# A change to a kernel

A Trainium2 kernel in raw Bass. Each change is traced through the code before it is run; then its result is given, and at the end why.

## The inputs

From the reference program:

~~~python
D_MODEL = 1024
BATCH = 1
SEQ = 256
DEPTH = 2
DEC_BATCH = 8
DEC_SEQ = 1
PAST_LEN = 2048
PAGE_SIZE = 128
N_RET_LAYERS = (DEPTH + 1) // 2
N_HG_LAYERS = DEPTH // 2
RET_HEADS = 4
RET_DK = D_MODEL // RET_HEADS
RET_DV = 2 * D_MODEL // RET_HEADS
RET_QK = RET_HEADS * RET_DK
RET_V = RET_HEADS * RET_DV
HG_EXPAND = 128
HG_HEADS = D_MODEL // HG_EXPAND
HG_DK = HG_EXPAND
HG_DV = D_MODEL // HG_HEADS
HG_W = HG_HEADS * HG_DK
D_FF = 2816
N_EXPERTS = 8
TOP_K = 2
D_FF_EXPERT = 3584
CHUNK = 64
ROPE_THETA = 10000.0
NORM_EPS = 1e-6
GN_EPS = 1e-5
kernel_name = "retnet_hgrn2_hybrid_moe_step"
F32 = jnp.float32
_drawn_inputs = setup_inputs
def setup_inputs(seed: int = 0) -> dict:
    key = jax.random.key(seed)
    ks = jax.random.split(key, 24)
    nrm = lambda k, shape, s: jax.random.normal(k, shape, F32) * s
    d = D_MODEL
    return {
        "x_prompt": nrm(ks[0], (BATCH, SEQ, d), 1.0),
        "x_sample": nrm(ks[1], (DEC_BATCH, DEC_SEQ, d), 1.0),
        "state_retention": nrm(ks[2], (N_RET_LAYERS, DEC_BATCH, RET_HEADS, RET_DK, RET_DV), 0.1),
        "state_hgrn": nrm(ks[3], (N_HG_LAYERS, DEC_BATCH, HG_HEADS, HG_DK, HG_DV), 0.5),
        "norm_mix_g": 1.0 + nrm(ks[4], (DEPTH, d), 0.02),
        "norm_ffn_g": 1.0 + nrm(ks[5], (DEPTH, d), 0.02),
        "final_norm_g": 1.0 + nrm(ks[6], (d,), 0.02),
        "ret_w_in": nrm(ks[7], (N_RET_LAYERS, d, 2 * RET_QK + 2 * RET_V), d ** -0.5),
        "ret_gn_g": 1.0 + nrm(ks[8], (N_RET_LAYERS, RET_V), 0.02),
        "ret_w_out": nrm(ks[9], (N_RET_LAYERS, RET_V, d), RET_V ** -0.5),
        "hg_w_in": nrm(ks[10], (N_HG_LAYERS, d, 4 * HG_W), d ** -0.5),
        "hg_lb_param": 1.0 + nrm(ks[11], (DEPTH, HG_W), 0.1),
        "hg_norm_g": 1.0 + nrm(ks[12], (N_HG_LAYERS, HG_HEADS * HG_DV), 0.02),
        "hg_w_out": nrm(ks[13], (N_HG_LAYERS, HG_HEADS * HG_DV, d), (HG_HEADS * HG_DV) ** -0.5),
        "ffn_w_gate": nrm(ks[14], (N_RET_LAYERS, d, D_FF), d ** -0.5),
        "ffn_w_up": nrm(ks[15], (N_RET_LAYERS, d, D_FF), d ** -0.5),
        "ffn_w_down": nrm(ks[16], (N_RET_LAYERS, D_FF, d), D_FF ** -0.5),
        "moe_router": nrm(ks[17], (N_HG_LAYERS, d, N_EXPERTS), d ** -0.5),
        "moe_w_gate": nrm(ks[18], (N_HG_LAYERS, N_EXPERTS, d, D_FF_EXPERT), d ** -0.5),
        "moe_w_up": nrm(ks[19], (N_HG_LAYERS, N_EXPERTS, d, D_FF_EXPERT), d ** -0.5),
        "moe_w_down": nrm(ks[20], (N_HG_LAYERS, N_EXPERTS, D_FF_EXPERT, d), D_FF_EXPERT ** -0.5),
    }
def setup_inputs(seed=0):
    import zlib
    import numpy as np
    out = dict(_drawn_inputs(seed))
    spreads = {}
    factors = {}
    for name, (base, spread) in spreads.items():
        noise = np.random.default_rng([zlib.crc32(name.encode()), seed]).standard_normal(out[name].shape)
        drawn = base * np.exp(spread * noise) if base else spread * noise
        out[name] = __import__('jax').numpy.asarray(drawn.astype(out[name].dtype))
    for name, factor in factors.items():
        out[name] = (out[name] * factor).astype(out[name].dtype)
    return out
~~~

## The kernel

This version passes the check below. Parts that the changes do not touch are left out, as marked.

~~~python
from contextlib import ExitStack
import numpy as np
import concourse.bass as bass
from concourse import mybir
ALU = mybir.AluOpType
ACT = mybir.ActivationFunctionType
F32 = mybir.dt.float32
F32R = mybir.dt.float32r
I32 = mybir.dt.int32
U32 = mybir.dt.uint32
AX = mybir.AxisListType
P = 128
D = 1024
KD = D // P
NP_ = 256
NS = 8
NT = NP_ + NS
PAST = 2048
RH, RDK, RDV = 4, 256, 512
# ... lines 20 to 22 left out
NE, FE = 8, 3584
C = 96
ROUNDS = -(-NT // C)
# ... lines 26 to 28 left out
PIECE = 4096
RING = 7
DRING = 3
N_SLOT = 3
HI_SLOT = 4
# ... lines 34 to 42 left out
HSLOTS = 3
AHEAD = 2
CONST = {}
# ... lines 46 to 49 left out
    CONST[_n] = (_at, _at + _w)
    _at += _w
NCONST = _at
FIRST = CONST["cos"][0]
def constants():
    c = np.zeros((P, NCONST), np.float32)
    def put(name, v):
        a, b = CONST[name]
        c[:v.shape[0], a:b] = v.reshape(v.shape[0], -1)
# ... lines 59 to 65 left out
    lg = np.log1p(-np.exp2(-5.0 - np.arange(RH)))
    s, t = np.arange(P)[:, None], np.arange(P)[None, :]
    scale = RDK ** -0.5
# ... lines 69 to 74 left out
    for st in range(2):
# ... lines 76 to 85 left out
    put("mean_gn", np.full((P, P), 1.0 / RDV, f))
    put("ones", np.ones((P, P), f))
    put("col_gn", np.broadcast_to(np.eye(8) / RDV, (P, 8, 8)).astype(f))
# ... lines 89 to 95 stand in the diff
    put("valid", va)
    put("reset", np.broadcast_to((np.arange(NP_) % CHUNK != 0), (P, NP_)).astype(f))
    lv = np.zeros((P, 7, P), f)
    for l in range(7):
        m = 1 << l
        lv[:, l] = (s // (2 * m) == t // (2 * m)) & (s % (2 * m) < m) & (t % (2 * m) >= m)
    put("lvl", lv)
    put("eps", np.broadcast_to(np.array([NEPS, GEPS]), (P, 2)).astype(f))
# ... lines 104 to 109 stand in the diff
PAIRS = NS * RH // 2
PAIR_TILE = [8 + 12 * p // 5 for p in range(PAIRS)]
# ... lines 112 to 122 left out
def fills():
    order = []
    add = order.append
# ... lines 126 to 131 left out
    def tile(kind, i):
        nonlocal n
        add(((kind, i), n % 4))
        n += 1
# ... lines 136 to 172 left out
        tile("wo", i)
# ... lines 174 to 178 left out
        tile("fd", i)
# ... lines 180 to 184 left out
    for t in range(16):
# ... lines 186 to 191 left out
        for p in products_after(t):
            for j in range(2 if p == 2 else 4):
                add(((("kt", j) if p == 1 else ("cr", j) if p == 2 else ("lv", max(p - 2, 0), j)), 4 + j))
        if t == 12:
# ... lines 196 to 214 stand in the diff
        assert name not in out
        out[name] = (b, count[b])
        count[b] += 1
    return out, count
def hybrid_step(nc, ins, outs):
    FILL, BANKS = fills()
    with ExitStack() as ctx:
        def sb(name, shape, dt=F32, scope=ctx):
            return scope.enter_context(nc.sbuf_tensor(name, shape, dt))
        def sem(name):
            return ctx.enter_context(nc.semaphore(name))
        cst = sb("cst", [P, NCONST])
        vec = sb("vec", [P, NVEC])
        lbt = sb("lbt", [P, 8, 8])
        small = sb("small", [P, 320])
        with ExitStack() as mixers:
            ring = sb("ring", [P, RING * PIECE], scope=mixers)
            x_mem = sb("xT", [P, KD * NT], scope=mixers)
            arena = sb("arena", [P, 14256], scope=mixers)
            h_mem = sb("hT", [P, KD * NT], scope=mixers)
            std = sb("std", [P, NT], scope=mixers)
            rstd = sb("rstd", [P, NT], scope=mixers)
# ... lines 237 to 256 left out
        earena = sb("expert_arena", [P, 9776])
        ps = ctx.enter_context(nc.psum_tensor("ps", [P, 8, 512], F32))
        def piece(s):
            return ring[:, s * PIECE:(s + 1) * PIECE]
        def cc(name):
            a, b = CONST[name]
            return cst[:, a:b]
        ident, ones = cc("ident"), cc("ones")
# ... lines 265 to 270 left out
        lvl = cc("lvl").bitcast(I32).rearrange("p (l m) -> p l m", l=7)
        eps_n, eps_g = cc("eps")[:, 0:1], cc("eps")[:, 1:2]
        def part(tensor, a, *shape):
            n = int(np.prod(shape))
            v = tensor[:, a:a + n]
            if len(shape) == 2:
                return v.rearrange("p (a b) -> p a b", a=shape[0])
            if len(shape) == 3:
                return v.rearrange("p (a b c) -> p a b c", a=shape[0], b=shape[1])
            return v
        xT = part(x_mem, 0, KD, NT)
        hT = part(h_mem, 0, KD, NT)
        scratch = (HI_SLOT + 1) * PIECE
# ... lines 284 to 320 left out
        hsq = part(arena, 2112, 8, NT)
        hk = part(arena, 4224, 8, NT)
        hgt = part(arena, 6336, 8, NT)
        bcum = part(arena, 8448, 8, NP_)
        i_tok = part(arena, 10496, 2, D)
# ... lines 326 to 332 stand in the diff
        osq = part(arena, 0, 8, NT)
# ... lines 334 to 344 stand in the diff
        y_out = cst[:, CONST["rowsel"][0]:CONST["rowsel"][1]]
        xe_hi = part(xe_parts, 0, 8, C)
        xe_lo = part(xe_parts, 8 * C, 8, C)
# ... lines 348 to 372 stand in the diff
        ya = part(ring, 0, 3, D)
        yb = part(ring, 3072, 3, D)
        yf = part(ring, 6144, 3, D)
# ... lines 376 to 391 left out
        squares = sem("squares")
        h_ready = sem("h_ready")
# ... lines 394 to 403 left out
        fw_lo_ok = sem("dense_weights_low")
        fw_used = sem("dense_weights_used")
# ... lines 406 to 412 stand in the diff
        unit_s = [sem(f"unit_state_in{j}") for j in range(UNITS)]
        unit_pe = sem("pair_multiplied")
# ... lines 415 to 424 left out
        hs_store = sem("hgrn_state_stored")
        hu_in = [sem(f"hunit_state_in{j}") for j in range(HUNITS)]
        hu_decayed = sem("hunit_decayed")
        hu_out = [sem(f"hunit_stored{j}") for j in range(HUNITS)]
        rt_in = sem("router_loaded")
        e_ok = sem("softmax_exp")
        mask_ok = sem("choice_ready")
        route_ok = sem("rounds_ready")
        rows_ok = sem("output_rows_ready")
        sel_ok = sem("selection_ready")
        x_scattered = sem("x_rows_scattered")
        x_row_in = sem("expert_x_rows_in")
        xg_full = sem("gathered")
        xe_hi_ok = sem("expert_x_high")
        xe_ok = sem("expert_x_low")
# ... lines 440 to 446 left out
        w_used = sem("expert_weights_used")
# ... lines 448 to 451 left out
        all_stored = sem("all_y_stored")
# ... lines 453 to 457 left out
        def bank(name, parts=P):
            return ps[0:parts, FILL[name][0], :]
        def filled(eng, name):
            b, k = FILL[name]
            eng.wait_ge(bank_full[b], k + 1)
        def frees(ins, name):
            ins.then_inc(bank_free[FILL[name][0]], 1)
        def freed(eng, name):
            b, k = FILL[name]
            eng.wait_ge(bank_free[b], k + 1)
# ... lines 468 to 525 left out
        for a, kind in enumerate(("hf", "hq", "hi", "hg")):
# ... lines 527 to 590 left out
        def bank_t(z):
            return ps[:, 6 + z, 0:4 * C].rearrange("p (a s) -> p a s", a=4)
# ... lines 593 to 597 left out
        hg_pout = outs["hg_p"][0, 0].rearrange("h d e -> d h e")
# ... lines 599 to 602 left out
        def _(sp):
            sp.wait_ge(s_x, 32)
            for n, (name, loads) in enumerate(dense):
                if n >= DRING:
                    consumed(sp, LAST_BLOCK[dense[n - DRING][0]])
                for j, (src, k, w) in enumerate(loads):
                    dst = piece(n % DRING)[:, j * k * w:(j + 1) * k * w].rearrange("p (k n) -> p k n", k=k)
# ... lines 610 to 615 left out
            def reused(e, t):
# ... lines 617 to 619 left out
                sp.wait_ge(w_used, e * NHALF + (2 * prev + 2 + HSLOTS))
            def load_piece(e, t):
                kind, c, z = EXPERT[t]
                sp.dma_start(moe_dest(kind, c, t), moe_source(e, kind, c, z)).then_inc(moe_arrived[t % RING], 16)
            def load_rows(i):
                sp.dma_start(x_row[0:C, :], y_scr[bass.ds(i * C, C), :]).then_inc(x_row_in, 16)
            for t in range(EP):
                if t == X_AT:
# ... lines 628 to 634 stand in the diff
                    for j in range(2):
                        sp.wait_ge(hu_out[j], 16 * len(range(j, HH, HUNITS)))
                elif t < RING:
                    filled(sp, LAST_READ[MOE_SLOT[t]])
                    if MOE_SLOT[t] == N_SLOT:
                        sp.wait_ge(hu_out[2], 16 * len(range(2, HH, HUNITS)))
# ... lines 641 to 653 left out
            rounds = sp.value_load(nri[0:1, 0:1], min_val=1, max_val=ROUNDS)
# ... lines 655 to 659 left out
        def _(pool):
# ... lines 661 to 696 left out
            for h in range(HH):
                freed(pool, ("ib", 1, h))
# ... lines 699 to 706 stand in the diff
                for w in range(2):
                    pool.indirect_dma_start(y_scr[:, :], bass.IndirectOffsetOnAxis(ap=rowi[0:m, w, t:t + 1], axis=0),
                                            h_tok[0:m, t, :], None).then_inc(x_scattered, 16)
            pool.wait_ge(all_stored, 1)
# ... lines 711 to 717 left out
        def _(act):
            A = nc.scalar
            steps = [0]
            def link(i):
                steps[0] += 1
                i.then_inc(act_step, 1)
                act.wait_ge(act_step, steps[0])
            act.dma_start(x_in[:, 0:2, :], ins["x_prompt"][0].rearrange("(t p) d -> p t d", p=P)).then_inc(s_x, 16)
            act.dma_start(x_in[0:NS, 2, :], ins["x_sample"].rearrange("b s d -> (b s) d")).then_inc(s_x, 16)
            act.dma_start(cst[:, 0:FIRST], ins["consts"][:, 0:FIRST]).then_inc(s_c, 16)
            for src, r, n in ((ins["norm_mix_g"].rearrange("l (k p) -> (l k) p", p=P), VEC["mix"], 16),
                              (ins["norm_ffn_g"].rearrange("l (k p) -> (l k) p", p=P), VEC["ffn"], 16),
                              (ins["ret_gn_g"].rearrange("l (k p) -> (l k) p", p=P), VEC["gn"], 16),
                              (ins["hg_norm_g"].rearrange("l (k p) -> (l k) p", p=P), VEC["hgn"], 8),
# ... lines 732 to 747 stand in the diff
            def gain(n, c):
                for k in (2 * c, 2 * c + 1):
                    A.activation(h_full[:, k, :], xT[:, k, :], ACT.Copy,
                                 scale=vec[:, GAIN[n] + k:GAIN[n] + k + 1]).then_inc(x_gain_ok, 1)
            def split_norm(n, hi):
                gain(n, 3)
                for c in range(4):
                    act.wait_ge(h_full_ok, 4 * n + c + 1)
                    A.copy(hi[:, 2 * c:2 * c + 2, :], h_full[:, 2 * c:2 * c + 2, :]).then_inc(h_hi_ok, 1)
# ... lines 757 to 891 left out
            for t in range(16):
# ... lines 893 to 917 left out
                if t == 12:
# ... lines 919 to 922 left out
                    freed(act, ("itr", 8))
                    for j in range(2):
# ... lines 925 to 960 stand in the diff
            def high(i, g):
# ... lines 962 to 964 left out
                act.wait_ge(w_used, i * NHALF + (g + 1))
                A.copy(half_hi(g), half_raw(g)).then_inc(w_hi_ok, 1)
            def x_high(i, z):
                act.wait_ge(xg_full, i * 2 + (z + 1))
                A.copy(xe_hi[:, 4 * z:4 * z + 4, :], bank_t(1 - z)).then_inc(xe_hi_ok, 1)
            def hidden_high(i, c, z):
# ... lines 971 to 977 stand in the diff
                A.copy(y_out[0:C, :], ps[0:C, 4:6, :].rearrange("p a n -> p (a n)")).then_inc(y_free, 1)
                act.wait_ge(y_free, i + 1)
                act.dma_start(y_scr[bass.ds(i * C, C), :], y_out[0:C, :]).then_inc(y_store, 16)
            with act.Fori(0, rounds) as r:
                with act.Fori(0, NE) as e:
                    i = r * NE + e
                    for g in range(NHALF):
# ... lines 985 to 997 left out
                        if g == AFTER_T3:
                            hidden_high(i, 3, 0)
                            x_high(i + 1, 0)
                        if g == AFTER_XB:
# ... lines 1002 to 1008 stand in the diff
                A.activation(ysq[0:m, :], yf[0:m, t, :], ACT.Square, accum_out=fsum[0:m, t:t + 1]).then_inc(fin_sq, 1)
# ... lines 1010 to 1012 left out
            for t in range(3):
# ... lines 1014 to 1016 left out
                else:
# ... lines 1018 to 1023 stand in the diff
                act.wait_ge(unit_out[s_], 16 * len(range(s_, NS * RH, UNITS)))
        @block.vector
        def _(dve):
            V = nc.vector
            steps = [0]
            def link(i):
                steps[0] += 1
                i.then_inc(dve_step, 1)
                dve.wait_ge(dve_step, steps[0])
# ... lines 1033 to 1045 left out
            def bounds():
                link(V.tensor_tensor(lbt[:, 0, :], a0, a1, ALU.max))
                link(V.tensor_tensor(lbt[:, 1, :], a0, lbt[:, 0, :], ALU.subtract))
                V.tensor_tensor(lbt[:, 2, :], a1, lbt[:, 0, :], ALU.subtract).then_inc(lb_in, 1)
# ... lines 1050 to 1052 left out
                link(V.tensor_tensor(lbt[:, 1, :], lbt[:, 1, :], lbt[:, 4, :], ALU.mult))
                link(V.tensor_tensor(lbt[:, 2, :], lbt[:, 2, :], lbt[:, 4, :], ALU.mult))
# ... lines 1055 to 1067 stand in the diff
                for c in range(5):
                    if c < 4:
# ... lines 1070 to 1095 left out
            def rotate(a):
                dst = qT if a < 4 else kT
# ... lines 1098 to 1222 left out
                    frees(V.tensor_tensor(xT[:, i, :], xT[:, i, :], bank(("fd", i))[:, 0:NT], ALU.add), ("fd", i))
# ... lines 1224 to 1247 left out
            def exponents(p):
# ... lines 1249 to 1251 left out
                L = lev[p % 2]
# ... lines 1253 to 1277 left out
            def operands(p):
                l = HG_LEVEL[p]
                dve.wait_ge(lev_exp, p)
                L = lev[p % 2]
# ... lines 1282 to 1288 left out
                else:
                    L = L.rearrange("p (h t) -> p h t", h=8)
# ... lines 1291 to 1365 left out
            V.reciprocal(rstd[0:8, :], std[0:8, :]).then_inc(r8_ok, 1)
            for h in range(HH + 1):
                if h < HH:
                    filled(dve, ("hrs", h))
                    frees(V.tensor_tensor(oH[:, h, :], oH[:, h, :], bank(("hrs", h))[:, 0:NT], ALU.mult), ("hrs", h))
                if h:
# ... lines 1372 to 1435 stand in the diff
                dve.wait_ge(xe_hi_ok, i * 2 + (z + 1))
                V.tensor_tensor(xe_lo[:, 4 * z:4 * z + 4, :], bank_t(1 - z), xe_hi[:, 4 * z:4 * z + 4, :].bitcast(F32),
                                ALU.subtract).then_inc(xe_ok, 1)
            def hidden_low(i, c, z):
# ... lines 1440 to 1447 stand in the diff
                    for g in range(NHALF):
                        dve.wait_ge(w_hi_ok, i * NHALF + (g + 1))
                        V.tensor_tensor(half_lo(g), half_raw(g), half_hi(g).bitcast(F32), ALU.subtract)\
                            .then_inc(w_lo_ok, 1)
                        if g in AFTER_U:
# ... lines 1453 to 1455 left out
                            dve.wait_ge(w_used, i * NHALF + (last_half("u", c) + 1 + HSLOTS))
# ... lines 1457 to 1462 left out
                        if g == AFTER_T3:
                            hidden_low(i, 3, 0)
# ... lines 1465 to 1470 stand in the diff
                    dve.wait_ge(ya_in[t], 32)
                    link(V.scalar_tensor_tensor(out=yf[0:m, t, :], in0=ya[0:m, t, :], scalar=wab[0:m, t, 0:1],
# ... lines 1473 to 1483 left out
        def _(pe):
            def claim(name):
                b, k = FILL[name]
                if k:
                    pe.wait_ge(bank_free[b], k)
            def close(ins, name):
                ins.then_inc(bank_full[FILL[name][0]], 1)
            def mm(out, lhsT, rhs, first=True, last=True):
                return nc.tensor.matmul(out, lhsT, rhs, start=first, stop=last)
# ... lines 1493 to 1503 left out
            close(i, ("xt", 4))
            pe.wait_ge(s_v, 80)
# ... lines 1506 to 1516 stand in the diff
                o = bank(name)[:, 0:NT]
                if k0 + base == 0:
# ... lines 1519 to 1706 left out
            def attention_product(p):
# ... lines 1708 to 1712 left out
                L = lev[p % 2].rearrange("p (h t) -> p h t", h=8)
                if p == 1:
                    L = lev[1].rearrange("p (n t) -> p n t", t=P)
# ... lines 1716 to 1727 left out
                else:
                    for j in range(4):
                        name = ("lv", max(p - 2, 0), j)
                        claim(name)
                        for a in range(4):
                            h, z = 2 * j + a // 2, a % 2
                            if p:
                                x, y = L[:, h, P * z:P * z + P], L[:, h, P * z:P * z + P]
                            else:
# ... lines 1737 to 1756 stand in the diff
                    freed(pe, ("lv", 7, j))
                freed(pe, ("cr", 0))
                freed(pe, ("cr", 1))
                for j in range(4):
                    claim(("ho", j))
                    for a in range(2):
                        h = 2 * j + a
                        o = bank(("ho", j))[:, 256 * a:256 * a + 256]
                        i0, i1 = i_tok[:, 0, P * h:P * h + P], i_tok[:, 1, P * h:P * h + P]
                        mm(o[:, 0:P], i0, att[:, h, 0, :])
                        mm(o[:, P:256], i0, cross[:, h, :], True, False)
                        i = mm(o[:, P:256], i1, att[:, h, 1, :], False, True)
                    close(i, ("ho", j))
# ... lines 1770 to 1775 left out
            for t in range(16):
# ... lines 1777 to 1782 left out
                    attention_product(p)
# ... lines 1784 to 1835 stand in the diff
                                            ident[0:C, 0:C])
                j.then_inc(xg_full, 1)
# ... lines 1838 to 1902 left out
def kernel(**inputs):
# ... lines 1904 to 1908 left out
    ins = {n: nc.dram_tensor("in_" + n, a.shape, mybir.dt.from_np(a.dtype), kind="ExternalInput").ap()
           for n, a in arrays.items()}
    outs = {n: nc.dram_tensor("out_" + n, s, F32, kind="ExternalOutput").ap() for n, s in OUTPUTS}
# ... lines 1912 to 1914 left out
~~~

## The check

Each version is built for the chip and then run in the instruction-level simulator with its race detector on. The run must end, and the outputs must be finite and agree with the reference within bounds. A version can fail by a data race, a semaphore race, a deadlock, NaN or inf, wrong values, a read of memory that it has not written, or a refusal by the build. The simulator fills memory that was never written with NaN and refuses most reads of bytes that still belong to an earlier tile.

## Change 1, to the kernel above

~~~diff
--- before.py
+++ after.py
@@ -89,7 +89,7 @@
     put("col_hg", np.broadcast_to(np.eye(8) / P, (P, 8, 8)).astype(f))
     put("rowsel", np.broadcast_to(np.eye(8)[:, :, None], (8, 8, P)).astype(f))
     put("ltri", (s < t).astype(f))
-    put("slot", np.broadcast_to(np.arange(C), (P, C)).astype(f))
+    put("slot", np.broadcast_to(np.arange(1, C + 1), (P, C)).astype(f))
     put("exp8", np.broadcast_to(np.arange(8), (P, 8)).astype(f))
     va = np.ones((P, 3), f)
     va[NS:, 2] = 0
@@ -104,6 +104,7 @@
     return c
 GAMMA = [float(np.float32(1.0 - 2.0 ** (-5 - h))) for h in range(RH)]
 GAIN = (0, 16, 8)
+GAIN3 = 24
 VEC = {"mix": 0, "ffn": 16, "gn": 32, "hgn": 48, "lb": 56}
 NVEC = 72
 QK_TILES = [[2 * h, 2 * h + 1, 8 + 2 * h, 9 + 2 * h] for h in range(RH)]
@@ -196,19 +197,23 @@
             for j in range(4):
                 add((("ho", j), 4 + j))
         if t == 13:
-            for j in range(2):
-                add((("hs", j), 2 + j))
             add((("hvar", 0), 4))
     for h in range(HH):
         add((("hrs", h), 4 + (h + 1) % 4))
     assert n % 4 == 0
     for i in range(8):
-        tile("hw", i)
-    add((("ms", 3), 7))
-    for j in range(12):
-        add((("tok", j), j % 6))
-    add((("lg", 0), 6))
-    add((("rk", 0), 7))
+        add((("hw", i), i % 3))
+        if i == 0:
+            add((("lg", 0), 7))
+            add((("ms", 3), 3))
+        if i in (0, 4):
+            for t in range(3):
+                add((("tok", t, i // 4), 4 + t))
+    add((("lgt", 0), 7))
+    add((("mst", 0), 3))
+    add((("hs", 0), 2))
+    add((("hs", 1), 0))
+    add((("rk", 0), 1))
     count = [0] * 8
     out = {}
     for name, b in order:
@@ -326,7 +331,6 @@
         cross = part(arena, 12544, 8, P)
         itmp = part(arena, 13568, 2, NT)
         lev = [part(ring, scratch + 2048 * j, 2048) for j in range(2)]
-        hs_out = part(ring, scratch, 8, P)
         hunit = [part(ring, a, NS, P) for a in (scratch + 4096, scratch + 5120, spare)]
         kd_tok = part(ring, scratch + 6144, 16, P)
         zeros = part(ring, scratch + 7168, 1, D)
@@ -334,11 +338,17 @@
         oH = hk
         fsmp = part(small, 64, 8, 8)
         tots = part(small, 128, 4, 8)
+        w_rt = part(small, 160, 8, 8)
+        w_pad = part(arena, 6336, 8, 32)
+        lg_row = arena[0:8, 6592:6592 + NT]
+        std_row = arena[0:1, 13568:13568 + NT]
         x_tok = part(earena, 0, 3, D)
         h_tok = part(earena, 3072, 3, D)
         gsel = part(earena, 6144, 3, C)
         act_g = part(earena, 6432, D)
         hide = part(earena, 7456, D)
+        hs_out = part(earena, 7456, 8, P)
+        g_row = cst[:, CONST["lvl"][0] - 128:CONST["lvl"][1]]
         frees_at = 9264
         gfin = cst[:, CONST["dmask"][0]:CONST["dmask"][1]]
         x_row = cst[:, CONST["lvl"][0] - 128:CONST["lvl"][1]]
@@ -348,25 +358,25 @@
         hide_hi = part(hide_parts, 0, 8, C)
         hide_lo = part(hide_parts, 8 * C, 8, C)
         RB = frees_at
-        w_rt = part(earena, RB, 8, 8)
+        reff = part(earena, RB, 3)
+        rstd_tok = part(earena, RB + 4, 3)
+        top2 = part(earena, RB + 8, 3, 2)
+        wsum = part(earena, RB + 16, 3)
+        wab = part(earena, RB + 20, 3, 2)
+        rounds_f = part(earena, RB + 28, 3)
+        nri = earena[:, RB + 32:RB + 33].bitcast(I32)
         lg = part(earena, RB + 64, 3, 8)
-        prb = part(earena, RB + 88, 3, 8)
         m8 = part(earena, RB + 112, 3, 8)
         ix = earena[:, RB + 136:RB + 160].bitcast(U32).rearrange("p (a b) -> p a b", a=3)
         ixf = part(earena, RB + 160, 3, 8)
-        oa = part(earena, RB + 184, 3, 8)
-        ob = part(earena, RB + 208, 3, 8)
+        oab = part(earena, RB + 184, 2, 3, 8)
         mm_ = part(earena, RB + 232, 3, 8)
         rk = part(earena, RB + 256, 4, 8)
-        r1 = part(earena, RB + 288, 3, 8)
-        reff = part(earena, RB + 312, 3)
-        wab = part(earena, RB + 440, 3, 4)
-        va = part(earena, RB + 452, 2, 3)
-        vt = part(earena, RB + 458, 2, 3)
-        rowf = part(earena, RB + 464, 2, 3)
-        rowi = earena[:, RB + 470:RB + 476].bitcast(U32).rearrange("p (a b) -> p a b", a=2)
-        nrf = part(earena, RB + 476, 4)
-        nri = earena[:, RB + 480:RB + 481].bitcast(I32)
+        r1 = part(earena, RB + 288, 2, 3, 8)
+        va = part(earena, RB + 336, 2, 3)
+        vt = part(earena, RB + 344, 2, 3)
+        rowf = part(earena, RB + 352, 2, 3)
+        rowi = earena[:, RB + 360:RB + 366].bitcast(U32).rearrange("p (a b) -> p a b", a=2)
         red3 = part(earena, RB + 484, 3)
         fsum = part(earena, RB + 488, 3)
         frs = part(earena, RB + 492, 3)
@@ -406,7 +416,8 @@
         x_gain_ok = sem("x_times_gain")
         o_hi_ok = sem("o_high")
         sq_summed = sem("squares_summed")
-        pad_ok = sem("pad_rows_cleared")
+        rt_ok = sem("router_times_gain")
+        h_tok_ok = sem("normed_rows_ready")
         e_in = sem("softmax_shifted")
         fin_in = sem("combined")
         s_store = sem("ret_state_stored")
@@ -628,7 +639,6 @@
                     sp.wait_ge(x_scattered, 96)
                     load_rows(2)
                 if t < RING and MOE_SLOT[t] == HI_SLOT + 1:
-                    sp.wait_ge(hs_store, 16)
                     filled(sp, ("lv", 7, 3))
                 elif t < RING and MOE_SLOT[t] == HI_SLOT + 2:
                     filled(sp, ("hs", 1))
@@ -699,8 +709,11 @@
                 pool.dma_start(hg_out[h], hunit[h % HUNITS]).then_inc(hu_out[h % HUNITS], 16)
                 if h and h - 1 + HUNITS < HH:
                     load_h(h - 1 + HUNITS)
-            for j in range(6, 12):
-                freed(pool, ("tok", j))
+            pool.dma_start(w_rt, ins["moe_router"][0].rearrange("(k p) e -> p k e", p=P)).then_inc(rt_in, 16)
+            pool.dma_start(gfin, ins["final_norm_g"].partition_broadcast(P)).then_inc(rt_in, 16)
+            freed(pool, ("lv", 4, 3))
+            pool.dma_start(g_row, ins["norm_ffn_g"][1].partition_broadcast(P)).then_inc(rt_in, 16)
+            pool.wait_ge(h_tok_ok, 3)
             pool.wait_ge(rows_ok, 1)
             for t in range(3):
                 m = P if t < 2 else NS
@@ -732,16 +745,15 @@
                               (ins["hg_lb_param"].rearrange("l (k p) -> (l k) p", p=P), VEC["lb"], 16)):
                 act.dma_start(vrow[r:r + n, :], src).then_inc(s_v, 16)
             def norm(n):
-                kind = ("wo", "fd", "hw")[n - 1]
-                sq = hsq if n == 3 else hT
+                kind = ("wo", "fd")[n - 1]
                 if not n:
                     for j in range(6):
                         freed(act, ("xt", j))
                 for c in range(4):
                     if n:
                         freed(act, (kind, 2 * c + 1))
-                    A.activation(sq[:, 2 * c:2 * c + 2, :], xT[:, 2 * c:2 * c + 2, :], ACT.Square).then_inc(squares, 1)
-                    if n < 3 and c < 3:
+                    A.activation(hT[:, 2 * c:2 * c + 2, :], xT[:, 2 * c:2 * c + 2, :], ACT.Square).then_inc(squares, 1)
+                    if c < 3:
                         gain(n, c)
                 filled(act, ("ms", n))
                 frees(A.activation(std[:, :], bank(("ms", n))[:, 0:NT], ACT.Sqrt, bias=eps_n), ("ms", n))
@@ -925,36 +937,32 @@
                         freed(act, ("ho", 2 * j))
                         freed(act, ("ho", 2 * j + 1))
                         A.activation(osq[:, 4 * j:4 * j + 4, :], oH[:, 4 * j:4 * j + 4, :], ACT.Square).then_inc(sq_ok, 1)
-                if t == 13:
-                    for j in range(2):
-                        filled(act, ("hs", j))
-                        frees(A.copy(hs_out[:, 4 * j:4 * j + 4, :], bank(("hs", j)).rearrange("p (a t) -> p a t", a=4)),
-                              ("hs", j))
-                    freed(act, ("hs", 0))
-                    freed(act, ("hs", 1))
-                    act.dma_start(hg_pout, hs_out).then_inc(hs_store, 16)
             filled(act, ("hvar", 0))
             frees(A.activation(std[0:8, :], bank(("hvar", 0), 8)[:, 0:NT], ACT.Sqrt, bias=eps_n[0:8]), ("hvar", 0))
             for h in range(HH):
                 freed(act, ("hrs", h))
                 A.copy(oH_hi[:, h, :], oH[:, h, :]).then_inc(o_hi_ok, 1)
+            def x_rows(q):
+                for t in range(3):
+                    m = P if t < 2 else NS
+                    filled(act, ("tok", t, q))
+                    frees(A.copy(x_tok[0:m, t, 512 * q:512 * q + 512], bank(("tok", t, q), m)), ("tok", t, q))
             for i in range(8):
                 ahead(("hw", i))
-            act.wait_ge(hs_store, 16)
-            norm(3)
-            act.wait_ge(h_ready, 20)
-            act.dma_start(w_rt, ins["moe_router"][0].rearrange("(k p) e -> p k e", p=P)).then_inc(rt_in, 16)
-            act.dma_start(gfin, ins["final_norm_g"].partition_broadcast(P)).then_inc(rt_in, 16)
-            for j in range(12):
-                filled(act, ("tok", j))
-                src = bank(("tok", j))
-                dst, t, q = (x_tok, j // 2, j % 2) if j < 6 else (h_tok, (j - 6) // 2, j % 2)
-                m = P if t < 2 else NS
-                if j >= 6 and t == 2:
-                    act.wait_ge(pad_ok, 1)
-                frees(A.copy(dst[0:m, t, 512 * q:512 * q + 512], src[0:m, :]), ("tok", j))
-            act.wait_ge(e_in, 1)
-            A.activation(prb, prb, ACT.Exp).then_inc(e_ok, 1)
+                freed(act, ("hw", i))
+                A.activation(hsq[:, i, :], xT[:, i, :], ACT.Square).then_inc(squares, 1)
+                if i == 5:
+                    x_rows(0)
+            filled(act, ("ms", 3))
+            frees(A.activation(std_row, bank(("ms", 3), 1)[:, 0:NT], ACT.Sqrt, bias=eps_n[0:1]), ("ms", 3))
+            x_rows(1)
+            for j in range(2):
+                filled(act, ("hs", j))
+                frees(A.copy(hs_out[:, 4 * j:4 * j + 4, :], bank(("hs", j)).rearrange("p (a t) -> p a t", a=4)),
+                      ("hs", j))
+            freed(act, ("hs", 0))
+            freed(act, ("hs", 1))
+            act.dma_start(hg_pout, hs_out).then_inc(hs_store, 16)
             act.wait_ge(route_ok, 1)
             rounds = act.value_load(nri[0:1, 0:1], min_val=1, max_val=ROUNDS)
             act.sem_inc(y_store, 16)
@@ -971,7 +979,11 @@
                 act.wait_ge(t_full, i * T_BANKS + turned(c, z))
                 A.copy(hide_hi[:, 4 * z:4 * z + 4, :], bank_t(z)).then_inc(hide_hi_ok, 1)
             for z in range(2):
-                x_high(0, z)
+                act.wait_ge(xg_full, z + 1)
+                for k in range(4):
+                    i = A.activation(xe_hi[:, 4 * z + k, :], bank_t(1 - z)[:, k, :], ACT.Copy,
+                                     scale=vec[:, GAIN3 + 4 * z + k:GAIN3 + 4 * z + k + 1])
+                i.then_inc(xe_hi_ok, 1)
             def store_y(i):
                 act.wait_ge(w_used, i * NHALF + HSLOTS)
                 act.wait_ge(y_store, i * 16 + 16)
@@ -1002,7 +1014,12 @@
                             x_high(i + 1, 1)
             store_y(rounds * NE)
             act.wait_ge(y_store, rounds * (16 * NE) + 32)
-            A.copy(frs[:, 0:1], red3[:, 0:1]).then_inc(all_stored, 1)
+            A.copy(frs[:, 0:1], rounds_f[:, 0:1]).then_inc(all_stored, 1)
+            act.wait_ge(e_in, 1)
+            for t in range(3):
+                m = P if t < 2 else NS
+                i = A.activation(top2[0:m, t, :], top2[0:m, t, :], ACT.Exp, scale=rstd_tok[0:m, t:t + 1])
+            i.then_inc(e_ok, 1)
             for t in range(3):
                 m = P if t < 2 else NS
                 act.wait_ge(fin_in, t + 1)
@@ -1018,6 +1035,7 @@
                     act.dma_start(outs["y_s"].rearrange("b s d -> (b s) d"), yf[0:NS, 2, :]).then_inc(out_done, 16)
             act.wait_ge(out_done, 48)
             act.wait_ge(s_store, 16 * RH)
+            act.wait_ge(hs_store, 16)
             for s_ in range(HUNITS):
                 act.wait_ge(hu_out[s_], 16 * len(range(s_, HH, HUNITS)))
             for s_ in range(UNITS):
@@ -1055,13 +1073,6 @@
                 link(V.tensor_tensor(lbt[:, 5, :], lbt[:, 1, :], lbt[:, 2, :], ALU.add))
                 link(V.tensor_tensor(lbt[:, 6, :], lbt[:, 5, :], lbt[:, 1, :], ALU.subtract))
                 link(V.tensor_scalar(lbt[:, 7, :], lbt[:, 6, :], -1.0, 1.0, ALU.mult, ALU.add))
-            def norm(n, gain):
-                freed(dve, ("ms", n))
-                link(V.reciprocal(rstd[:, :], std[:, :]))
-                filled(dve, ("ms", n))
-                for k in range(KD):
-                    V.scalar_tensor_tensor(out=hT[:, k, :], in0=xT[:, k, :], scalar=vec[:, gain + k:gain + k + 1],
-                                           in1=rstd[:, :], op0=ALU.mult, op1=ALU.mult).then_inc(h_ready, 1)
             def split_norm(n, hi, lo):
                 freed(dve, ("ms", n))
                 link(V.reciprocal(rstd[:, :], std[:, :]))
@@ -1372,64 +1383,74 @@
                     dve.wait_ge(o_hi_ok, RH + h)
                     V.tensor_tensor(oH_lo[:, h - 1, :], oH[:, h - 1, :], oH_hi[:, h - 1, :].bitcast(F32), ALU.subtract)\
                         .then_inc(o_ok, 1)
+            dve.wait_ge(rt_in, 16)
+            link(V.memset(w_pad, 0.0))
+            V.tensor_tensor(w_pad[:, :, 0:8], w_rt,
+                            vec[:, GAIN3:GAIN3 + 8].unsqueeze(2).to_broadcast([P, 8, 8]), ALU.mult).then_inc(rt_ok, 1)
+            V.memset(lg, 0.0)
+            V.memset(mm_, 0.0)
             residual("hw")
-            norm(3, VEC["ffn"] + 8)
-            V.memset(h_tok[:, 2, :], 0.0).then_inc(pad_ok, 1)
-            link(V.memset(lg, 0.0))
             filled(dve, ("lg", 0))
+            frees(V.tensor_copy(lg_row, bank(("lg", 0), 8)[:, 0:NT]), ("lg", 0))
+            filled(dve, ("lgt", 0))
+            V.tensor_copy(lg[:, 0:2, :], bank(("lgt", 0))[:, 0:16].rearrange("p (t e) -> p t e", t=2))
+            frees(V.tensor_copy(lg[0:NS, 2, :], bank(("lgt", 0), NS)[:, 16:24]), ("lgt", 0))
+            freed(dve, ("lgt", 0))
             for t in range(3):
-                m = P if t < 2 else NS
-                i = V.tensor_copy(lg[0:m, t, :], bank(("lg", 0))[0:m, 8 * t:8 * t + 8])
-            frees(i, ("lg", 0))
-            freed(dve, ("lg", 0))
-            link(V.reduce_max(red3, lg, AX.X))
-            V.tensor_tensor(prb, lg, red3.unsqueeze(2).to_broadcast([P, 3, 8]), ALU.subtract).then_inc(e_in, 1)
-            dve.wait_ge(e_ok, 1)
-            link(V.reduce_sum(red3, prb, AX.X))
-            link(V.reciprocal(fsum, red3))
-            link(V.tensor_tensor(prb, prb, fsum.unsqueeze(2).to_broadcast([P, 3, 8]), ALU.mult))
+                i = V.max(m8[:, t, :], lg[:, t, :])
+            link(i)
             for t in range(3):
-                link(V.max(m8[:, t, :], prb[:, t, :]))
-                i = V.max_index(ix[:, t, :], m8[:, t, :], prb[:, t, :])
+                i = V.max_index(ix[:, t, :], m8[:, t, :], lg[:, t, :])
             link(i)
             link(V.tensor_copy(ixf, ix))
-            valid = cc("valid")
-            for t in range(3):
-                V.tensor_scalar(oa[:, t, :], cc("exp8"), ixf[:, t, 0:1], valid[:, t:t + 1], ALU.is_equal, ALU.mult)
-                i = V.tensor_scalar(ob[:, t, :], cc("exp8"), ixf[:, t, 1:2], valid[:, t:t + 1], ALU.is_equal, ALU.mult)
+            experts = cc("exp8").unsqueeze(1).to_broadcast([P, 3, 8])
+            for w in range(2):
+                i = V.tensor_tensor(oab[:, w], experts, ixf[:, :, w:w + 1].to_broadcast([P, 3, 8]), ALU.is_equal)
             link(i)
-            V.tensor_tensor(mm_, oa, ob, ALU.add).then_inc(mask_ok, 1)
-            link(V.tensor_tensor(wab[:, :, 2], m8[:, :, 0], m8[:, :, 1], ALU.add))
-            link(V.reciprocal(wab[:, :, 3], wab[:, :, 2]))
-            V.tensor_tensor(wab[:, :, 0], m8[:, :, 0], wab[:, :, 3], ALU.mult)
-            V.tensor_tensor(wab[:, :, 1], m8[:, :, 1], wab[:, :, 3], ALU.mult)
+            V.tensor_tensor(mm_[:, 0:2, :], oab[:, 0, 0:2, :], oab[:, 1, 0:2, :], ALU.add)
+            V.tensor_tensor(mm_[0:NS, 2, :], oab[0:NS, 0, 2, :], oab[0:NS, 1, 2, :], ALU.add).then_inc(mask_ok, 1)
+            filled(dve, ("mst", 0))
+            V.reciprocal(rstd_tok[:, 0:2], bank(("mst", 0))[:, 0:2])
+            frees(V.reciprocal(rstd_tok[0:NS, 2:3], bank(("mst", 0), NS)[:, 2:3]), ("mst", 0))
+            V.tensor_scalar(rowf, ixf[:, :, 0:2].rearrange("p t w -> p w t"), float(C), float(C), ALU.mult, ALU.add)
             filled(dve, ("rk", 0))
             frees(V.tensor_copy(rk, bank(("rk", 0))[:, 0:32].rearrange("p (a e) -> p a e", a=4)), ("rk", 0))
             freed(dve, ("rk", 0))
+            freed(dve, ("mst", 0))
             dve.wait_ge(mask_ok, 1)
-            link(V.tensor_scalar(reff, rk[:, 0:3, 0], 1.0, None, ALU.add))
-            link(V.tensor_tensor(reff, reff, mm_[:, :, 0], ALU.mult))
-            link(V.tensor_scalar(reff, reff, -1.0, None, ALU.add))
+            V.scalar_tensor_tensor(out=reff, in0=rk[:, 0:3, 0], scalar=1.0, in1=mm_[:, :, 0], op0=ALU.add, op1=ALU.mult)
+            V.tensor_tensor(r1, rk[:, 0:3, :].unsqueeze(1).to_broadcast([P, 2, 3, 8]), oab, ALU.mult)
+            link(V.reduce_max(rounds_f[:, 0:1], rk[:, 3, :], AX.X))
             for t in range(3):
-                j = V.tensor_scalar(gsel[:, t, :], cc("slot"), reff[:, t:t + 1], None, ALU.is_equal)
-            j.then_inc(sel_ok, 1)
-            link(V.reduce_max(nrf[:, 0:1], rk[:, 3, :], AX.X))
-            link(V.memset(nrf[:, 1:2], 1.0))
-            for r in range(1, ROUNDS):
-                link(V.tensor_scalar(nrf[:, 2:3], nrf[:, 0:1], float(r * C), None, ALU.is_gt))
-                link(V.tensor_tensor(nrf[:, 1:2], nrf[:, 1:2], nrf[:, 2:3], ALU.add))
-            V.tensor_copy(nri, nrf[:, 1:2]).then_inc(route_ok, 1)
+                m = P if t < 2 else NS
+                i = V.tensor_scalar(gsel[0:m, t, :], cc("slot")[0:m], reff[0:m, t:t + 1], rstd_tok[0:m, t:t + 1],
+                                    ALU.is_equal, ALU.mult)
+            i.then_inc(sel_ok, 1)
+            V.tensor_scalar(rounds_f[:, 1:2], rounds_f[:, 0:1], float(C), 1.0, ALU.is_gt, ALU.add)
+            V.tensor_scalar(rounds_f[:, 2:3], rounds_f[:, 0:1], float(2 * C), None, ALU.is_gt)
+            link(V.reduce_sum(va, r1, AX.X))
+            V.tensor_tensor(nri, rounds_f[:, 1:2], rounds_f[:, 2:3], ALU.add).then_inc(route_ok, 1)
             dve.sem_inc(hide_ok, 1)
-            for w, o in enumerate((oa, ob)):
-                link(V.tensor_tensor(r1, rk[:, 0:3, :], o, ALU.mult))
-                link(V.reduce_sum(va[:, w, :], r1, AX.X))
-                link(V.tensor_scalar(rowf[:, w, :], ixf[:, :, w], float(C), float(C), ALU.mult, ALU.add))
-                link(V.tensor_tensor(rowf[:, w, :], rowf[:, w, :], va[:, w, :], ALU.add))
-                for r in range(1, ROUNDS):
-                    link(V.tensor_scalar(vt[:, w, :], va[:, w, :], float(r * C), float((NE - 1) * C), ALU.is_ge,
-                                         ALU.mult))
-                    link(V.tensor_tensor(rowf[:, w, :], rowf[:, w, :], vt[:, w, :], ALU.add))
-            V.tensor_copy(rowi, rowf).then_inc(rows_ok, 1)
+            V.tensor_scalar(vt, va, float(C), None, ALU.is_ge)
+            link(V.tensor_tensor(rowf, rowf, va, ALU.add))
+            link(V.scalar_tensor_tensor(out=vt, in0=va, scalar=float(2 * C), in1=vt, op0=ALU.is_ge, op1=ALU.add))
+            V.scalar_tensor_tensor(out=rowi, in0=vt, scalar=float((NE - 1) * C), in1=rowf, op0=ALU.mult, op1=ALU.add)\
+                .then_inc(rows_ok, 1)
+            dve.wait_ge(rt_in, 48)
+            filled(dve, ("hs", 1))
+            for t in range(3):
+                m = P if t < 2 else NS
+                freed(dve, ("tok", t, 1))
+                V.scalar_tensor_tensor(out=h_tok[0:m, t, :], in0=x_tok[0:m, t, :], scalar=rstd_tok[0:m, t:t + 1],
+                                       in1=g_row[0:m, :], op0=ALU.mult, op1=ALU.mult).then_inc(h_tok_ok, 1)
+            dve.wait_ge(hs_store, 16)
+            for z in range(2):
+                dve.wait_ge(xe_hi_ok, z + 1)
+                for k in range(4):
+                    i = V.scalar_tensor_tensor(out=xe_lo[:, 4 * z + k, :], in0=bank_t(1 - z)[:, k, :],
+                                               scalar=vec[:, GAIN3 + 4 * z + k:GAIN3 + 4 * z + k + 1],
+                                               in1=xe_hi[:, 4 * z + k, :].bitcast(F32), op0=ALU.mult, op1=ALU.subtract)
+                i.then_inc(xe_ok, 1)
             dve.wait_ge(route_ok, 1)
             rounds = dve.value_load(nri[0:1, 0:1], min_val=1, max_val=ROUNDS)
             def x_low(i, z):
@@ -1440,8 +1461,6 @@
                 dve.wait_ge(hide_hi_ok, i * T_BANKS + turned(c, z))
                 V.tensor_tensor(hide_lo[:, 4 * z:4 * z + 4, :], bank_t(z),
                                 hide_hi[:, 4 * z:4 * z + 4, :].bitcast(F32), ALU.subtract).then_inc(hide_lo_ok, 1)
-            for z in range(2):
-                x_low(0, z)
             with dve.Fori(0, rounds) as r:
                 with dve.Fori(0, NE) as e:
                     i = r * NE + e
@@ -1465,6 +1484,11 @@
                             x_low(i + 1, 0)
                         if g == AFTER_XB:
                             x_low(i + 1, 1)
+            V.tensor_tensor(top2, m8[:, :, 0:2], m8[:, :, 0:1].to_broadcast([P, 3, 2]), ALU.subtract).then_inc(e_in, 1)
+            dve.wait_ge(e_ok, 1)
+            link(V.reduce_sum(wsum, top2, AX.X))
+            link(V.reciprocal(wsum, wsum))
+            link(V.tensor_tensor(wab, top2, wsum.unsqueeze(2).to_broadcast([P, 3, 2]), ALU.mult))
             for t in range(4):
                 if t < 3:
                     m = P if t < 2 else NS
@@ -1506,11 +1530,10 @@
             close(nc.tensor.transpose(bank(("xt", 5))[:, 0:NVEC], vrow[0:NVEC, :], ident[0:NVEC, 0:NVEC]), ("xt", 5))
             def mean_square(n):
                 claim(("ms", n))
-                sq = hsq if n == 3 else hT
                 for k in range(KD):
                     if k % 2 == 0:
                         pe.wait_ge(squares, 4 * n + k // 2 + 1)
-                    i = mm(bank(("ms", n))[:, 0:NT], cc("mean_d"), sq[:, k, :], k == 0, k == KD - 1)
+                    i = mm(bank(("ms", n))[:, 0:NT], cc("mean_d"), hT[:, k, :], k == 0, k == KD - 1)
                 close(i, ("ms", n))
             def product(n, x_hi, x_lo, ready=None):
                 name, _, _, _, _, _, k0, k1, base = blocks[n]
@@ -1737,20 +1760,9 @@
                                 x, y = hk[:, h, P * z:P * z + P], hq[:, h, P * z:P * z + P]
                             i = mm(bank(name)[:, P * a:P * a + P], x, y)
                         close(i, name)
-            def state_product():
-                freed(pe, ("itr", 6))
-                freed(pe, ("itr", 7))
+            def head_outputs():
                 for j in range(4):
                     freed(pe, ("kt", j))
-                for j in range(2):
-                    claim(("hs", j))
-                    for a in range(4):
-                        h = 4 * j + a
-                        for st in range(2):
-                            i = mm(bank(("hs", j))[:, P * a:P * a + P], kd_tok[:, 2 * h + st, :],
-                                   i_tok[:, st, P * h:P * h + P], st == 0, st == 1)
-                    close(i, ("hs", j))
-            def head_outputs():
                 freed(pe, ("itr", 6))
                 freed(pe, ("itr", 7))
                 for j in range(4):
@@ -1784,52 +1796,88 @@
                 if t == 12:
                     head_outputs()
                 if t == 13:
-                    state_product()
                     head_squares()
             pe.wait_ge(r8_ok, 2)
             for h in range(HH):
                 claim(("hrs", h))
                 close(mm(bank(("hrs", h))[:, 0:NT], rowsel[0:8, h, :], rstd[0:8, :]), ("hrs", h))
+            def finished(k):
+                freed(pe, ("hw", k))
+                if not k:
+                    pe.wait_ge(rt_ok, 1)
+                    claim(("lg", 0))
+                i = mm(bank(("lg", 0), 32)[:, 0:NT], w_pad[:, k, :], xT[:, k, :], k == 0, k == 7)
+                if k == 7:
+                    close(i, ("lg", 0))
+                for t in range(3):
+                    m = P if t < 2 else NS
+                    name = ("tok", t, k // 4)
+                    if k % 4 == 0:
+                        claim(name)
+                    i = nc.tensor.transpose(bank(name)[0:m, P * (k % 4):P * (k % 4) + P], xT[:, k, P * t:P * t + m], ident)
+                    if k % 4 == 3:
+                        close(i, name)
+                if not k:
+                    claim(("ms", 3))
+                pe.wait_ge(squares, 12 + k + 1)
+                i = mm(bank(("ms", 3), 1)[:, 0:NT], cc("mean_d")[:, 0:1], hsq[:, k, :], k == 0, k == 7)
+                if k == 7:
+                    close(i, ("ms", 3))
+            def state_product(j):
+                freed(pe, ("itr", 6))
+                freed(pe, ("itr", 7))
+                claim(("hs", j))
+                for a in range(4):
+                    h = 4 * j + a
+                    for st in range(2):
+                        i = mm(bank(("hs", j))[:, P * a:P * a + P], kd_tok[:, 2 * h + st, :],
+                               i_tok[:, st, P * h:P * h + P], st == 0, st == 1)
+                close(i, ("hs", j))
             for i in range(8):
                 for n in blocks_of(("hw", i)):
                     product(n, oH_hi, oH_lo, (lambda k: pe.wait_ge(o_ok, RH + k + 1)) if i == 0 else None)
-            mean_square(3)
-            pe.wait_ge(h_ready, 20)
-            for j in range(12):
-                src, t, q = (xT, j // 2, j % 2) if j < 6 else (hT, (j - 6) // 2, j % 2)
-                m = P if t < 2 else NS
-                claim(("tok", j))
-                for a in range(4):
-                    i = nc.tensor.transpose(bank(("tok", j))[0:m, P * a:P * a + P], src[:, 4 * q + a, P * t:P * t + m],
-                                            ident)
-                close(i, ("tok", j))
-            pe.wait_ge(rt_in, 32)
-            claim(("lg", 0))
+                if i:
+                    finished(i - 1)
+            finished(7)
+            freed(pe, ("lg", 0))
+            claim(("lgt", 0))
             for t in range(3):
                 m = P if t < 2 else NS
-                for k in range(KD):
-                    i = mm(bank(("lg", 0))[0:m, 8 * t:8 * t + 8], hT[:, k, P * t:P * t + m], w_rt[:, k, :], k == 0, k == 7)
-            close(i, ("lg", 0))
+                i = nc.tensor.transpose(bank(("lgt", 0), m)[:, 8 * t:8 * t + 8], lg_row[:, P * t:P * t + m], ident[0:8, 0:8])
+            close(i, ("lgt", 0))
+            freed(pe, ("ms", 3))
+            claim(("mst", 0))
+            for t in range(3):
+                m = P if t < 2 else NS
+                i = nc.tensor.transpose(bank(("mst", 0), m)[:, t:t + 1], std_row[:, P * t:P * t + m], ident[0:1, 0:1])
+            close(i, ("mst", 0))
+            state_product(0)
             pe.wait_ge(mask_ok, 1)
             claim(("rk", 0))
             for t in range(4):
                 for s in range(min(t + 1, 3)):
-                    i = mm(bank(("rk", 0))[:, 8 * t:8 * t + 8], cc("ltri") if s == t else ones, mm_[:, s, :],
+                    m = P if s < 2 else NS
+                    i = mm(bank(("rk", 0))[:, 8 * t:8 * t + 8], (cc("ltri") if s == t else ones)[0:m, :], mm_[0:m, s, :],
                            s == 0, s == min(t, 2))
             close(i, ("rk", 0))
-            for j in range(6, 12):
-                freed(pe, ("tok", j))
-            freed(pe, ("rk", 0))
-            pe.wait_ge(route_ok, 1)
-            rounds = pe.value_load(nri[0:1, 0:1], min_val=1, max_val=ROUNDS)
-            pe.sem_inc(w_used, HSLOTS)
+            state_product(1)
+            for j in range(2):
+                freed(pe, ("hs", j))
+            for t in range(3):
+                freed(pe, ("tok", t, 1))
+            for name in ("lgt", "mst", "rk"):
+                freed(pe, (name, 0))
             pe.wait_ge(sel_ok, 1)
             for z in range(2):
                 for k in range(4 * z, 4 * z + 4):
                     for t in range(3):
-                        j = mm(ps[:, 7 - z, C * (k % 4):C * (k % 4) + C], h_tok[:, t, P * k:P * k + P], gsel[:, t, :],
+                        m = P if t < 2 else NS
+                        j = mm(ps[:, 7 - z, C * (k % 4):C * (k % 4) + C], x_tok[0:m, t, P * k:P * k + P], gsel[0:m, t, :],
                                t == 0, t == 2)
                 j.then_inc(xg_full, 1)
+            pe.wait_ge(route_ok, 1)
+            rounds = pe.value_load(nri[0:1, 0:1], min_val=1, max_val=ROUNDS)
+            pe.sem_inc(w_used, HSLOTS)
             def turn_rows(z):
                 for k in range(4 * z, 4 * z + 4):
                     j = nc.tensor.transpose(ps[:, 7 - z, C * (k % 4):C * (k % 4) + C], x_row[0:C, P * k:P * k + P],
~~~

### Trace

1. Hunks in order.
- `slot` counts 1..C; `GAIN3 = 24`.
- Fills: `hw` on banks 0..2 (`i % 3`), `lg` 7, `ms 3` bank 3, `tok (t,q)` banks 4..6, `lgt` 7, `mst` 3, `hs` 2 and 0, `rk` 1.
- Views: `w_rt` in `small` 160..224; `w_pad`, `lg_row`, `std_row` in `arena`; `hs_out` in `earena` 7456; `g_row` in `cst`; router buffers repacked.
- Semaphores: `pad_ok` goes; `rt_ok`, `h_tok_ok` come.
- SP drops a `hs_store` wait. Pool takes over the loads on `rt_in`, now three of them.
- ACT: per-tile squares, `x_rows`, late `hs_out`, scaled `xe_hi`, late exp. DVE: `w_pad`, routing, `h_tok`, scaled `xe_lo`, late softmax. PE: `finished(k)`, transposed logits, split `state_product(j)`, gather from `x_tok`.

2. Does the slot shift agree? `reff = (rk + 1) * mm_` gives 0 for a token not chosen and rank+1 for a chosen one. Slots 1..96 then match ranks 0..95, and 0 matches nothing. The old code subtracted 1 and counted from 0. Equivalent.

3. Rows 8..127 of the third tile, formerly masked by `valid`: `V.memset(mm_, 0.0)` and the write to `mm_[0:NS, 2, :]` keep them out of the counts. PE also contracts only `mm_[0:m, s, :]`. `gsel` is written and read on `[0:m]`. `rstd_tok` column 2 is written on 8 rows, and its readers use `[0:m]`. Those uses are covered.

4. PSUM fills. `lg` accumulates in bank 7 over k=0..7 and `ms 3` in bank 3, while `hw` uses 0..2 and `tok` 4..6, so no second group opens in a bank with a group still running. Within a `tok` bank, four transposes to disjoint columns accumulate nothing. `lgt` claims bank 7 after `freed(pe, ("lg", 0))`; `mst` claims bank 3 after `ms 3` is freed. `hs 0` on bank 2 follows `hw 5`, and `hs 1` on bank 0 follows `hw 6`; `claim` waits for each. `rk` on bank 1 follows `hw 7`. These fit the fill order: PE issues `hs 0`, `rk`, `hs 1` on three different banks.

5. Squares: norms 0..2 give 4 each, hence 12, and the new loop adds 8. `pe.wait_ge(squares, 12 + k + 1)` runs 13..20. No surplus wait. The removed `h_ready` waits belonged to the removed `hT` of norm 3.

6. Now the router loads. Pool issues
`pool.dma_start(w_rt, ...).then_inc(rt_in, 16)`
`pool.dma_start(gfin, ...).then_inc(rt_in, 16)`
with nothing between them, then `freed(pool, ("lv", 4, 3))` and the `g_row` load, also `+16` on `rt_in`. DVE does `dve.wait_ge(rt_in, 16)` and reads `w_rt` into `w_pad`.
Which 16 increments meet that wait? It is meant to be those of `w_rt`. With both loads in flight, 10 from `w_rt` and 6 from `gfin` also make 16, as would 16 from `gfin`.

7. Can queue order close step 6? Both are on Pool's queue. In the DMA page, the Trainium skill states that each transfer's engines finish independently and post +1 each, that two in-flight DMAs sharing one semaphore can satisfy a wait before the first has landed, and that one semaphore per in-flight slot is needed. The shapes differ too: `w_rt` is many 32-byte runs, `gfin` a partition broadcast of 1024 floats. Pool waits on nothing for `w_rt` before issuing `gfin`. The old code had both on `rt_in` but its printed wait was for the total, `pe.wait_ge(rt_in, 32)`, which only completion of both could meet. The new threshold of 16 lies below what can be pending. This is a semaphore race.

8. The later `dve.wait_ge(rt_in, 48)` needs all three loads, so it is sound. The rest of the kernel keeps in-flight transfers apart, as `hu_in` per unit and `moe_arrived` per slot show.

9. `g_row` covers the whole of `lvl`. Is it loaded while masks of levels after ("lv",4,3) are still needed? Pool first passes `freed(pool, ("ib", 1, h))` for all eight h. Where the `ib` fills fall in the `t` loop is left out, so the page does not decide whether that follows ("lv",7,j).

10. `hs_out` sits on `hide`. ACT stores it after `freed(act, ("hs", 0))` and `("hs", 1)`; DVE waits `hs_store` 16 before the first `xe_lo`. `kd_tok` lies in ring piece 6, and SP reloads `HI_SLOT + 2` only after `filled(sp, ("hs", 1))`; dropping `hs_store` for piece 5 matches the departure of `hs_out` from it.

11. The late softmax. `top2 = m8 - m8[0]` is taken on all 128 rows; `lg` was cleared, so rows 8..127 of tile 2 give 0 - 0 = 0. ACT exponentiates only `top2[0:m, t, :]`, m=8 for t=2. Then `V.reduce_sum(wsum, top2)` yields 0 on those rows, `V.reciprocal(wsum, wsum)` yields inf, and `wab = top2 * wsum` is 0·inf, a NaN. The old softmax gave 1/8 there. The printed combine reads `wab[0:m, ...]`, so outputs are spared, yet a non-finite value exists on the way.

12. Exp order: DVE increments `e_in` after its expert loop, ACT waits for it after its own loop, DVE then waits `e_ok`. No cycle appears. Scale by `rstd_tok` is applied to the difference, which equals the difference of normalised logits since `w_pad` carries the gain.

13. Weighing: the ambiguous `rt_in` wait is met before the expert loop and stands on every schedule, because the second increment is ordered neither after the wait nor after the increment of `w_rt`. The inf on idle rows comes only near the end. The forecast is a semaphore race on `rt_in`, with the infinite reciprocal as the second possibility.

Verdict before the run: it fails with a semaphore race (chance of passing: 10 in 100).

### Result

The version failed with a semaphore race.

~~~text
SemaphoreRace: DVE (I-3717) waits for semaphore $188 router_loaded >= 16, which can be met by Pool (I-725) (incremented it to 16) and also by Pool (I-728) (incremented it to 48): on hardware the wait may pass after either.
~~~

## Trying a fix

Step 6 found it: `dve.wait_ge(rt_in, 16)` is I-3717. I-725, reaching 16, is the `w_rt` load; I-728, reaching 48, matches the third load, `g_row`. A Pool wait after `w_rt` orders both later loads behind the counted increments, leaving the total of 48 unchanged.

~~~diff
--- before.py
+++ after.py
@@ -711,4 +711,5 @@
                     load_h(h - 1 + HUNITS)
             pool.dma_start(w_rt, ins["moe_router"][0].rearrange("(k p) e -> p k e", p=P)).then_inc(rt_in, 16)
+            pool.wait_ge(rt_in, 16)
             pool.dma_start(gfin, ins["final_norm_g"].partition_broadcast(P)).then_inc(rt_in, 16)
             freed(pool, ("lv", 4, 3))
~~~

Only `w_rt` can supply the first 16, and the wait for 48 still needs all three loads. Pool waits only for its own DMA, so no cycle appears, and no semaphore or memory is added. What remains is what the race may have hidden: `g_row` overwriting `lvl` too early, or the infinite reciprocal on idle rows of `wsum`. The printed readers avoid those rows, so a pass is likelier than not. Chance of passing: 73 in 100.

The patched version produced NaN or inf.

~~~text
NonfiniteError: expert_arena has 240 nonfinite elements, 31.25%
~~~

### A second try, on top of the first

The first fault is gone, and another that it hid now shows, the one of step 11. Of 128·3·2 = 768 elements, 31.25% is 240, which is 120 rows times the two choices: rows 8..127 of the third tile. There `lg` is 0, so `top2` is 0 - 0. ACT exponentiates only `top2[0:m, t, :]`, `reduce_sum` leaves `wsum` at 0, and `V.reciprocal(wsum, wsum)` gives inf. The product `wab` reads that `wsum` broadcast over two columns and would make 0·inf; the count fits either. The new late softmax set it off. The repair here makes the divisor nonzero there and leaves real rows alone. Exponentiating every row would read unwritten `rstd_tok`, so the sum is clamped at 0.5; a real row sums to at least about 1.

~~~diff
--- before.py
+++ after.py
@@ -1489,4 +1489,5 @@
             dve.wait_ge(e_ok, 1)
             link(V.reduce_sum(wsum, top2, AX.X))
+            link(V.tensor_scalar(wsum, wsum, 0.5, None, ALU.max))
             link(V.reciprocal(wsum, wsum))
             link(V.tensor_tensor(wab, top2, wsum.unsqueeze(2).to_broadcast([P, 3, 2]), ALU.mult))
~~~

Idle rows now give 1/0.5 = 2 and `wab` = 0·2 = 0. Real rows sum exp(0) and a nonnegative term, above the clamp, so their weights do not move. The added instruction is linked on both sides, and `link` counts its own steps. The run had reached the end of the expert loop, so most hazards are behind; the left-out combine, with `fsum` no longer filled on all rows, is the remaining risk. Chance of passing: 86 in 100.

The patched version passed the check.

The run confirms both patches: the wait for 16 is no longer ambiguous, and the non-finite values on idle rows are gone. It was not run on a chip. The Pool wait cures the race but gives up the overlap of `w_rt` with `gfin` and `g_row`. The clamp was run only on top of it. "The printed readers avoid those rows" is false: the `wab` product reads `wsum` on every row. By the printed lines the clamp changes no output: it only removes the non-finite values that the check refuses on rows that the combine does not read, and part of that combine is left out.

## Why change 1 failed

A wait for at least a count is safe against an increment it did not count where that increment is ordered after the wait, or after the increments that were counted. Pool's wait supplies the second order. Before the change the total of both loads, asked for by `pe.wait_ge(rt_in, 32)`, protected these lines, since no single load can meet it.

The Trainium skill's DMA page gives the hardware side: each engine posts its own +1, transfers in flight finish independently, and an intermediate count does not tell which bytes have landed. A chip is exposed too: DVE could multiply router weights that have not landed. No chip run shows it.

The second fault has its own rule: a reciprocal taken over whole tiles gives inf wherever an idle row's divisor is 0, so give it a nonzero divisor there, or narrow it, its readers or both to the valid rows, so that no inf is read. Before the change the softmax over all rows kept those sums positive. Here the printed combine takes `wab[0:m, t, 0:1]`, so those lines keep the idle rows out of the output.

The trace in hindsight. The forecast before the first run was right: steps 6 and 7 decided it, and the message confirms both. It adds that the load bringing the count to 48 can also meet the wait. One sentence of step 8 is false: the rest of the kernel does not always keep in-flight transfers apart, since ACT's two loads of `x_in` share `s_x`, where the printed wait, `sp.wait_ge(s_x, 32)`, asks for the total.

Step 11's second fault was not reported until the race was mended; the next run then stopped on it, as step 13 had allowed. The patched version holds those sums at 0.5 or more. Step 9 rested on left-out lines. The patched version still loads `g_row` after the same `freed(pool, ("lv", 4, 3))`, now also behind the `w_rt` load, and the simulator raised nothing against it; that settles nothing for the chip.

To carry over. When a change adds a DMA to a semaphore or lowers a wait on it, check that no other load that can be in flight could supply the awaited count; a wait below the pending total needs its own semaphore, or the later loads held back until the counted one has landed or the wait has passed. When an operation is narrowed to the valid rows, check what the whole-tile operations after it compute on the rest.
